# A change to a kernel

A Trainium2 kernel in Tile. Each change is traced through the code before it is run; then its result is given, and at the end why.

## The inputs

From the reference program:

~~~python
D_MODEL = 1024
BATCH = 1
SEQ = 2048
DEPTH = 1
MIX_WIDTH = D_MODEL
SSM_WIDTH = D_MODEL // 4
NSA_WIDTH = D_MODEL // 2
LRU_WIDTH = D_MODEL // 4
S5_GROUP = 16
S5_GROUPS = SSM_WIDTH // S5_GROUP
S5_STATE = 64
HEAD_DIM = 64
NSA_Q_HEADS = NSA_WIDTH // HEAD_DIM
NSA_KV_HEADS = 2
NSA_GQA = NSA_Q_HEADS // NSA_KV_HEADS
NSA_KV_WIDTH = NSA_KV_HEADS * HEAD_DIM
CMP_LEN = 32
CMP_STRIDE = 16
SEL_LEN = 64
SEL_TOPK = 8
WINDOW = 256
Q_BLOCK = 64
LRU_HEADS = 4
LRU_HEAD_DIM = LRU_WIDTH // LRU_HEADS
CONV_WIDTH = 4
LRU_C = 8.0
REL_BUCKETS = 32
REL_MAX_DIST = 128
D_FF = ((8 * D_MODEL // 3 + 255) // 256) * 256
IN_WIDTH = SSM_WIDTH + NSA_WIDTH + 6 * NSA_KV_WIDTH + 3 * NSA_Q_HEADS + 2 * LRU_WIDTH
NEG_INF = -1e9
FORCE_BONUS = 1e4
RMS_EPS = 1e-6
kernel_name = 'hymba_s5_nsa_rglru_trunk'
~~~

The reference program's inputs, by name, type and shape:

~~~text
x: float32 [1, 2048, 1024]
rel_bias_table: float32 [32, 8]
norm_mix: float32 [1, 1024]
w_in: float32 [1, 1024, 2072]
w_out: float32 [1, 1024, 1024]
s5_lam_re: float32 [1, 16, 64]
s5_lam_im: float32 [1, 16, 64]
s5_log_dt: float32 [1, 16]
s5_b_re: float32 [1, 16, 64, 16]
s5_b_im: float32 [1, 16, 64, 16]
s5_c_re: float32 [1, 16, 16, 64]
s5_c_im: float32 [1, 16, 16, 64]
s5_d: float32 [1, 256]
s5_w_glu: float32 [1, 256, 512]
nsa_pe_k: float32 [1, 32, 64]
nsa_w1_k: float32 [1, 2048, 64]
nsa_w2_k: float32 [1, 64, 64]
nsa_pe_v: float32 [1, 32, 64]
nsa_w1_v: float32 [1, 2048, 64]
nsa_w2_v: float32 [1, 64, 64]
lru_conv_w: float32 [1, 4, 256]
lru_conv_b: float32 [1, 256]
lru_w_a: float32 [1, 4, 64, 64]
lru_b_a: float32 [1, 256]
lru_w_x: float32 [1, 4, 64, 64]
lru_b_x: float32 [1, 256]
lru_lam: float32 [1, 256]
norm_ffn: float32 [1, 1024]
w_gate: float32 [1, 1024, 2816]
w_up: float32 [1, 1024, 2816]
w_down: float32 [1, 2816, 1024]
norm_final: float32 [1024]
~~~

## The kernel

This version passes the check below. Parts that the changes do not touch are left out, as marked.

~~~python
import bisect
import heapq
import math
from contextlib import ExitStack
import numpy as np
import concourse.bass as bass
import concourse.tile as tile
from concourse import mybir
F32 = mybir.dt.float32
F32R = mybir.dt.float32r
F16 = mybir.dt.float16
BF = mybir.dt.bfloat16
I32 = mybir.dt.int32
AF = mybir.ActivationFunctionType
OP = mybir.AluOpType
AX = mybir.AxisListType
PSUM = bass.MemoryType.PSUM
DRAM = bass.MemoryType.DRAM
T = 2048
D = 1024
KT = 8
FF = 22
EPS = 1e-6
BIG = float(2 ** 30)
RND = 12582912.0
GC = math.sqrt(2.0 / math.pi)
GA = 0.044715
TILES = ["lx0", "lg0", "lx1", "lg1", "u0", "u1", "kc", "vc", "ks", "kw", "q0", "q1", "q2", "q3"]
MM, DVE, ACT = 1 / 2400, 1 / 960, 1 / 1400
# ... lines 30 to 36 stand in the diff
    (1, ["u0", "u1", "lx0", "lg0", "lx1", "lg1", "kc", "vc", "ks", "kw", "q0", "q1", "q2", "q3"], True),
    (0, ["ks", "kw", "q0", "q1", "q2", "q3"], True),
]
class Side:
    def __init__(self):
        self.q, self.wait = [], 0
    def add(self, gen):
        self.q.append(gen)
    def step(self):
# ... lines 46 to 57 left out
class Ref:
    def __init__(self):
        self.v, self.users, self.old, self.kind = None, [], [], None
class Task:
    pass
class Plan:
    def __init__(self):
        self.tasks, self.rings = [], {}
    def new(self, ref, ring, bufs):
        r = self.rings.setdefault(ring, [])
        r.append(ref)
        ref.old += r[-1 - bufs:-bufs]
    def bank(self, ref, kind):
        ref.kind = kind
    def add(self, eng, cost, key, fn, deps=(), new=(), use=(), lat=None):
        t = Task()
        t.eng, t.cost, t.key, t.fn, t.n = eng, cost, key, fn, len(self.tasks)
        t.lat = LAT if lat is None else lat
        t.deps, t.new = list(deps), list(new)
        t.refs = set(new) | set(use)
        for r in t.refs:
# ... lines 79 to 84 stand in the diff
        for t in self.tasks:
            d = {x.n: x for x in t.deps}
            for r in t.new:
                for o in r.old:
                    d.update((x.n, x) for x in o.users)
                r.left = len(r.users)
            t.wait = len(d)
            t.bank = next((r for r in t.new if r.kind), None)
            for x in d.values():
                x.next.append(t)
# ... lines 95 to 101 stand in the diff
        while len(order) < len(self.tasks):
            while future and future[0][0] <= now:
                _, _, t, done = heapq.heappop(future)
                if done is None:
                    bisect.insort(ready[t.eng], (t.key, t.n, t))
# ... lines 107 to 114 stand in the diff
                    continue
                for c in h:
# ... lines 117 to 127 stand in the diff
                    free[e] = now + t.cost
                    heapq.heappush(future, (free[e], -1, None, ()))
                    mine = [r for r in t.refs if r.kind]
                    if mine:
# ... lines 132 to 138 stand in the diff
            if len(order) < len(self.tasks):
                now = max(now, future[0][0])
        for t in order:
            t.fn()
class K:
    def __init__(self, tc, io, out, ctx):
        self.tc, self.io, self.out, self.ctx = tc, io, out, ctx
        self.nc = nc = tc.nc
        self.V, self.S, self.G, self.PE = nc.vector, nc.scalar, nc.gpsimd, nc.tensor
        self.dma = nc.sync.dma_start
        self.dp = ctx.enter_context(tc.tile_pool(name="dram", bufs=1, space=DRAM))
        self.keep = ctx.enter_context(tc.tile_pool(name="keep", bufs=1))
        ctx.enter_context(tc.manual_schedule())
        d = lambda name, shape: self.dp.tile(shape, F32, name=name)
# ... lines 153 to 162 stand in the diff
        self.s5T = d("s5T", [128, 16, 128])
        self.ident = self.load("ident")
        self.gates = self.keep.tile([128, 16, 24], F32, name="gates")
        self.vmax = self.keep.tile([128, 2, 16], F32, name="vmax")
        self.ssq = self.keep.tile([128, 2, 16], F32, name="ssq")
        self.rstd = self.keep.tile([128, 2, 8], F32, name="rstd")
    def load(self, name, pool=None, **k):
        src = self.io[name]
        t = (pool or self.keep).tile(list(src.shape), F32, name=name, **k)
        self.dma(t, src)
        return t
    def act(self, o, i, f=AF.Copy, **k):
        return self.S.activation(o, i, f, **k)
    def ts(self, o, i, a, op0=OP.mult, b=None, op1=None, eng=None):
        eng = eng or self.V
        if op1 is None:
            return eng.tensor_scalar(o, i, a, None, op0=op0)
        return eng.tensor_scalar(o, i, a, b, op0=op0, op1=op1)
    def stt(self, o, a, s, b, op0, op1, eng=None, **k):
        return (eng or self.V).scalar_tensor_tensor(o, a, s, b, op0=op0, op1=op1, **k)
    def tt(self, o, a, b, op, eng=None):
        return (eng or self.V).tensor_tensor(o, a, b, op=op)
    def mm(self, o, l, r, start, stop):
        return self.PE.matmul(o, l, r, start=start, stop=stop)
    def rsqrt(self, pool, ms, k, scale, o=None):
# ... lines 188 to 194 left out
        for _ in range(3):
# ... lines 196 to 204 left out
    def turn(self, psum, x, hi, lo, c0):
# ... lines 206 to 213 left out
    def split(self, pool, raw, shape, name, bufs, heng=None, leng=None):
        hi = pool.tile(shape, F32R, name=name + "h", bufs=bufs)
        lo = pool.tile(shape, F32R, name=name + "l", bufs=bufs)
# ... lines 217 to 220 left out
        self.tt(lo, raw, hi.bitcast(F32), OP.subtract, eng=leng or self.G)
        return hi, lo
    def phase_a(self):
        tc, io = self.tc, self.io
        with ExitStack() as ctx:
            pool = ctx.enter_context(tc.tile_pool(name="pa", bufs=1))
            psum = ctx.enter_context(tc.tile_pool(name="pa_ps", bufs=1, space=PSUM))
# ... lines 228 to 366 left out
        self.dma(t, bass.AP(tensor=v.tensor, offset=v.offset, ap=[[0, 128], [1, v.shape[0]]]))
    def feat_unit(self, f, q, hq, w):
        pool, psum, c0 = self.pool, self.psum, 512 * q
# ... lines 370 to 386 left out
        elif f[0] == "u":
# ... lines 388 to 390 left out
            self.dma(self.uS[ct][:, :, 64 * q:64 * q + 64].rearrange("s p n -> p s n"), t)
            if ct == 1 and q == 3:
                self.s2.add(self.s5_main())
        elif f in ("kc", "vc"):
# ... lines 395 to 397 left out
            self.dma(self.kcS[i][:, :, 32 * q:32 * q + 32], t)
            if i == 1 and q == 3:
# ... lines 400 to 406 stand in the diff
            self.act(h, p, scale=sc)
            if f[0] == "q":
# ... lines 409 to 416 stand in the diff
            self.mm(p, lh[:, k], rl[:, k], False, False)
            self.mm(p, ll[:, k], rh[:, k], False, k == KT - 1)
            if hook and k % 2:
                hook()
    def tok_weights(self, wt, a, b):
        r = self.pool.tile([128, KT, 64], F32, name="wtraw")[:, :, :b - a]
        self.dma(r, self.io["wzt"][a // 64] if b - a == 64 else self.io["wzg"])
        def f():
            self.V.tensor_copy(wt[0][:, :, a:b], r)
            self.tt(wt[1][:, :, a:b], r, wt[0][:, :, a:b].bitcast(F32), OP.subtract, eng=self.G)
# ... lines 427 to 472 left out
        self.ex = self.small_exp(x, tl)
# ... lines 474 to 497 left out
    def gelu2(self, x, x2, th, o, eng=None):
        eng = eng or self.G
        self.tt(x2, x, x, OP.mult, eng=eng)
        self.ts(x2, x2, GA, OP.mult, 1.0, OP.add)
        self.tt(x2, x2, x, OP.mult, eng=eng)
        yield
        self.act(th, x2, AF.Tanh, scale=GC)
# ... lines 505 to 526 left out
        self.act(e, tr, AF.Exp, scale=c4[:, ct, 0:1])
        self.act(t2, tr, AF.Tanh, scale=c4[:, ct, 1:2])
# ... lines 529 to 535 left out
        self.act(t2, t2, AF.Sqrt, scale=-0.25)
# ... lines 537 to 548 left out
    def mix_out(self, i, q, y):
        hi = self.pool.tile([128, 512], F32R, name="stage", bufs=3)
        lo = self.pool.tile([128, 512], F32R, name="stage", bufs=3)
        self.act(hi, y)
        self.tt(lo, y, hi.bitcast(F32), OP.subtract, eng=self.G)
        for t, d in ((hi, self.mixS[0]), (lo, self.mixS[1])):
            self.dma(d[i, :, q * 512:(q + 1) * 512], t.bitcast(F32))
    def cmul(self, o, a, b, t, eng=None):
        self.tt(t[0], a[0], b[0], OP.mult, eng=eng)
        self.tt(t[1], a[1], b[1], OP.mult, eng=eng)
        self.tt(o[0], t[0], t[1], OP.subtract, eng=eng)
        self.tt(t[0], a[0], b[1], OP.mult, eng=eng)
        self.tt(t[1], a[1], b[0], OP.mult, eng=eng)
        self.tt(o[1], t[0], t[1], OP.add, eng=eng)
    def s5_prep(self):
        pool, psum, io = self.pool, self.psum, self.io
# ... lines 565 to 577 left out
        self.act(th, x, AF.Tanh, scale=0.5)
# ... lines 579 to 601 left out
        em, rc, mag, q, cm, sr = tl(), tl(), tl(), tl(), tl(), tl()
# ... lines 603 to 612 left out
        P = [pool.tile([128, 9, 8], F32, name=f"pw{i}") for i in range(2)]
# ... lines 614 to 619 left out
        den, t0, t1 = tl(), tl(), tl()
# ... lines 621 to 708 left out
    def s5_main(self):
        pool, psum = self.pool, self.psum
# ... lines 711 to 713 left out
        def get(j):
            U = pool.tile([128, 2, 256], F32, name="s5u", bufs=2)
            TL = pool.tile([128, 2, 128], F32, name="s5tl", bufs=2)
            c5 = pool.tile([128, 1056], F32, name="b4", bufs=2)
            self.dma(U, un[j // 4][:, 2 * (j % 4):2 * (j % 4) + 2])
            self.dma(c5, self.s5S[j])
            self.dma(TL, self.s5T[:, 2 * j:2 * j + 2])
            return U, TL, c5
        nxt = get(0)
        yield 6
        for j in range(8):
# ... lines 725 to 733 left out
            A, B = (self.w(n, 512, 2).rearrange("p (a b) -> p a b", a=2) for n in ("sA", "sB"))
# ... lines 735 to 743 left out
            A, B = (self.w(n, 512, 2).rearrange("p (a b) -> p a b", a=2) for n in ("sA", "sB"))
# ... lines 745 to 763 left out
        for q in range(4):
# ... lines 765 to 775 left out
            for m in range(2):
# ... lines 777 to 787 left out
                hi = pool.tile([128, 64, 8], F32R, name="stage", bufs=3)
                lo = pool.tile([128, 64, 8], F32R, name="stage", bufs=3)
# ... lines 790 to 795 left out
    def compress(self):
        pool, psum, io = self.pool, self.psum, self.io
        self.KC = self.keep.tile([128, 2, 128], F32R, name="KC")
        self.vcT = self.keep.tile([128, 128], F32, name="vcT")
        for i, n in enumerate("kv"):
            pe = self.load("pe_" + n, pool, tag="cpe")
            acc = psum.tile([128, 512], F32, name="cacc", bufs=1)[:, :127]
            tiles = {}
            def get(j):
                v = lambda k: self.w(f"l{k + j % 2}").rearrange("p (a b) -> p a b", b=128)
                tiles[j] = v(0), v(2)
                self.dma(tiles[j][0], io["w1_" + n][:, 4 * j:4 * j + 4])
                self.dma(tiles[j][1], self.kcS[i][:, 4 * (j % 4):4 * (j % 4) + 4])
            get(0)
            yield 3
            for j in range(8):
# ... lines 812 to 819 left out
                n0 = j // 4
# ... lines 821 to 832 left out
            else:
                for kv in range(2):
                    self.mm(po[:, 128 * kv:128 * kv + 128], w2[:, 128 * kv:128 * kv + 128], g, True, True)
                hi = self.w("l3", 256)
# ... lines 837 to 842 left out
    def phase_b(self, qts=range(16)):
        tc, io = self.tc, self.io
        with ExitStack() as ctx:
            pool = ctx.enter_context(tc.tile_pool(name="pb", bufs=1, reuse_waits="tile"))
            psum = ctx.enter_context(tc.tile_pool(name="pb_ps", bufs=1, space=PSUM, reuse_waits="tile"))
# ... lines 848 to 865 left out
    def attn_setup(self, gs):
        pool, psum, io, P = self.pool, self.psum, self.io, self.G
# ... lines 868 to 877 stand in the diff
        self.VV = [pool.tile([128, 16, 2, 128], F16, name=f"VV{b}") for b in range(2)]
        self.VC = pool.tile([128, 2, 128], F16, name="VC")
        self.Ft = self.load("ftab", pool)
        vm = pool.tile([128, 3], F32, name="vm")
        self.V.tensor_reduce(vm[:, 1:3], self.vmax, axis=AX.X, op=OP.max)
        self.V.tensor_reduce(vm[:, 0:1], self.vcT, axis=AX.X, op=OP.max, apply_absolute_value=True)
        pv = psum.tile([128, 512], F32, name="B0", bufs=1)
        self.PE.transpose(pv[:3, :128], vm, self.ident)
# ... lines 886 to 888 left out
        on3 = pool.tile([128, 4, 128], F32, name="Pc", bufs=1)[:3, 0]
# ... lines 890 to 907 left out
        self.Bc = pool.tile([128, 8, 16], F32, name="Bc")
        self.V.memset(self.Bc, BIG)
        self.V.tensor_copy(self.Bc[:, :, :15], self.Bw[:, :, 159:384:16])
        self.zero = pool.tile([128, 32], F32, name="zero")
        self.V.memset(self.zero, 0.0)
# ... lines 913 to 918 stand in the diff
        for n in range(12):
            r = Ref()
            name, key = ("mix0", "mix1", "xh")[n % 3], n - 5
            plan.new(r, name, 1)
            ld, sp, k, to = (self.v_load, self.v_split, n, self.vjob) if n < 4 else (self.wo_load, self.wo_split, n - 4, self.wjob)
            def load(r=r, name=name, ld=ld, k=k):
                r.v = self.pool.tile([128, D], F32, name=name, bufs=1)
                ld(r.v, k)
            a = plan.add("SP", .5, key, load, new=[r], lat=3)
# ... lines 928 to 953 left out
    def bias_rows(self):
# ... lines 955 to 958 left out
        for h in range(8):
# ... lines 960 to 963 left out
            self.dma(self.rS[:, h], R)
            yield 2
    def skew(self, rs):
        a = rs[:, :, :]
        return bass.AP(tensor=a.tensor, offset=a.offset + 127, ap=[[8 * 512 - 1, 128], [512, 8], [1, 384]])
# ... lines 969 to 987 stand in the diff
        n = 8 * qt + 8
# ... lines 989 to 998 stand in the diff
        plan.new(pc, "pc", 2)
        def qk():
            ps.v = self.bank(ps).rearrange("p (a b) -> p a b", a=4)
            o = ps.v[:, :, :n]
            q1, qb = q.v
            for h in range(4):
                self.PE.matmul(o[:, h], q1[:, h], self.KC[:64, kv, :n], start=h == 0, stop=False, skip_group_check=True)
            for h in range(4):
# ... lines 1007 to 1026 stand in the diff
            for h in range(4):
                self.PE.transpose(pt.v[:n, h], Pc.v[:, h, :n], self.ident)
        plan.bank(pt, "M2")
# ... lines 1030 to 1040 stand in the diff
        G["nbd"] = []
        if qt < 4:
            return
        rc, acc, mm8 = (Ref() for _ in range(3))
# ... lines 1045 to 1084 stand in the diff
        qt, kv = G["g"]
        pool, psum, plan = self.pool, self.psum, self.plan
        hh = 4 * kv + h
# ... lines 1088 to 1099 stand in the diff
        def blocks(x):
            return x.rearrange("p (b k) -> p b k", k=64)
        c, prev, done = 0, [], {}
        for bi, (br, lo, hi) in enumerate(banks):
            n = hi - lo + 1
            ps = Ref()
            plan.bank(ps, "S")
            key = i - 1.5 + .5 * bi / len(banks)
            def qk(ps=ps, br=br, lo=lo, n=n):
                ps.v = self.bank(ps)
                o = ps.v[:, :128 * n]
                ks = slice(128 * lo, 128 * (lo + n))
                q1, qb = q.v
                self.mm(o, q1[:, h], self.KB[br][:64, kv, ks], True, False)
# ... lines 1114 to 1130 stand in the diff
                            sel.v[:, 2 * lo:2 * lo + 2 * far, None].to_broadcast([128, 2 * far, 64]), acc, first)
                    if not first:
                        return
                    if qt >= 4:
                        add(P.v[:, c + m:c + m + 128], ps.v[:, m:m + 128], nbt.v[:, h], acc, not far)
                        add(P.v[:, c + m + 128:c + m + 256], ps.v[:, m + 128:m + 256], self.Bw[:, hh, 256:], acc, False)
                    else:
# ... lines 1138 to 1144 stand in the diff
        m = min(C, W + 1024)
# ... lines 1146 to 1154 stand in the diff
        G.setdefault("exps", []).extend(exps)
        n = len(tiles)
        groups = [(a, min(n, a + 4)) for a in range(0, n, 4)]
        first = {0: min(j for j, t in enumerate(tiles) if t[0] == 0), 1: 0}
        last = {b: max(j for j, t in enumerate(tiles) if t[0] == b) for b in range(2)}
        reg = {0: 1, 1: 2}
        plan.bank(O, "O")
        pc = G["pc"]
        def cmp():
# ... lines 1164 to 1166 left out
            self.mm(O.v[:, 0, 64:], pc.v[1][:c, h], self.VC[:c, kv, 64:], False, True)
        chain = [plan.add("PE", 200 * MM, i + .05, cmp, G["pcd"], new=[O], use=[pc])]
        for gi, (a, z) in enumerate(groups):
            k = z - a
            pt, ph, pl = Ref(), Ref(), Ref()
            plan.bank(pt, "T")
            plan.new(ph, "pth", 3)
            plan.new(pl, "ptl", 3)
            key = i + .9 * gi / len(groups)
# ... lines 1176 to 1188 stand in the diff
                    o = O.v[:, reg[b]]
                    v = self.VV[b][:, kt, kv]
# ... lines 1191 to 1199 stand in the diff
            plan.new(G["O"], "Osb", OSB)
        def out():
# ... lines 1202 to 1208 stand in the diff
        pool, plan = self.pool, self.plan
        den, O, key = G["den"], G["O"], G["i"] + 4
# ... lines 1211 to 1225 stand in the diff
        def fin():
            mt.v = pool.tile([128, 4, 64], F32, name="mt", bufs=2)
            self.tt(mt.v, o()[:, :, 0, :64], o()[:, :, 0, 64:], OP.add, eng=self.G)
        a = plan.add("Pool", 2.75, key + .1, mul, [a] + G["outs"], use=[sc, O])
        for b in (1, 2):
            a = plan.add("Pool", 1.25, key + .1, lambda b=b: self.tt(o()[:, :, 0], o()[:, :, 0], o()[:, :, b], OP.add, eng=self.G),
                         [a], use=[O])
        a = plan.add("Pool", .7, key + .1, fin, [a], new=[mt], use=[O])
        self.mts = [(mt, a)] if kv == 0 else self.mts + [(mt, a)]
    def w_out_tile(self, qt, i):
        plan, pool, psum, mts = self.plan, self.pool, self.psum, self.mts
        t = slice(qt * 128, qt * 128 + 128)
        mix, xh, pt = Ref(), Ref(), Ref()
# ... lines 1239 to 1254 stand in the diff
        xl = plan.add("SP", .5, i - .5, xload, new=[xh], lat=3)
        plan.bank(pt, "T")
        def turn():
            pt.v = self.bank(pt).rearrange("p (a b) -> p a b", a=4)
            for kv in range(2):
# ... lines 1260 to 1271 stand in the diff
            d = slice(512 * dh, 512 * dh + 512)
# ... lines 1273 to 1279 stand in the diff
                    self.mm(ps.v, mix.v[0][:, k], self.wo[0][:, k, d], n == 0, False)
                    self.mm(ps.v, mix.v[0][:, k], self.wo[1][:, k, d], False, False)
                    self.mm(ps.v, mix.v[1][:, k], self.wo[0][:, k, d], False, n == KT - 1)
# ... lines 1283 to 1294 stand in the diff
                self.row_scales(0)
        plan.add("ACT", .1, key + 8, store, adds, use=[xh], lat=2.5)
    def phase_c(self):
        tc, io = self.tc, self.io
        with ExitStack() as ctx:
            pool = ctx.enter_context(tc.tile_pool(name="pc", bufs=1, reuse_waits="tile"))
            psum = ctx.enter_context(tc.tile_pool(name="pc_ps", bufs=1, space=PSUM, reuse_waits="tile"))
            self.pool, self.psum = pool, psum
            hq, xs, gu, wd, wr, gt, acc, raw = {}, {}, {}, {}, {}, {}, {}, {}
# ... lines 1304 to 1332 left out
            def unit(half, f, q, hook=None):
# ... lines 1334 to 1341 left out
                hi = pool.tile([128, 512], F32R, name="gh", bufs=5)
                lo = pool.tile([128, 512], F32R, name="gl", bufs=5)
# ... lines 1344 to 1346 left out
            def piece(half, gi, t, dh):
# ... lines 1348 to 1350 left out
                for f in (2 * gi, 2 * gi + 1):
                    h, lo = (x[:, c] for x in gt[f, q])
# ... lines 1353 to 1372 left out
            def accload(i):
                acc[i] = pool.tile([128, D], F32, name="acc", bufs=8)
# ... lines 1375 to 1394 left out
            for half in range(2):
                qa, qb, b = 2 * half, 2 * half + 1, NU * half
                for gi in range(11):
                    for j in range(2):
                        f = 2 * gi + j
                        if half == 0 and f == 0:
                            steps = iter([fn for i in range(4, 8) for fn in (lambda i=i: xnorm(i), lambda i=i: xturn(i))])
# ... lines 1402 to 1446 left out
def host(inputs):
# ... lines 1448 to 1451 left out
    col = {"u": 0, "q": 256, "kc": 768, "vc": 896, "ks": 1024, "vs": 1152, "kw": 1280, "vw": 1408, "g": 1536,
# ... lines 1453 to 1483 left out
    o["ident"] = np.eye(128, dtype=f)
    for n in "kv":
        w1 = np.zeros((128, 32, 128), f)
        w2 = np.zeros((128, 128), f)
        for h in range(2):
            s = slice(64 * h, 64 * h + 64)
            w1[s, :, s] = a["nsa_w1_" + n][0].reshape(32, 64, 64).transpose(1, 0, 2)
            w2[s, s] = a["nsa_w2_" + n][0]
        if n == "k":
# ... lines 1493 to 1499 stand in the diff
    o["norm_ffn"] = a["norm_ffn"][0]
    o["norm_final"] = a["norm_final"]
    o["tab"] = np.concatenate([a["rel_bias_table"], np.ones((32, 8), f)], axis=0)
# ... lines 1503 to 1507 left out
    oh[32, (dist < 0) | (dist >= 256)] = BIG
# ... lines 1509 to 1522 left out
def kernel(**inputs):
# ... lines 1524 to 1527 left out
    for n, v in host(inputs).items():
        arrays[f"in_{n}"] = v
        io[n] = nc.dram_tensor(f"in_{n}", v.shape, mybir.dt.from_np(v.dtype), kind="ExternalInput").ap()
# ... lines 1531 to 1535 left out
~~~

## The check

Each version is built for the chip and then run in the instruction-level simulator with its race detector on. The run must end, and the outputs must be finite and agree with the reference within bounds. A version can fail by a data race, a semaphore race, a deadlock, NaN or inf, wrong values, a read of memory that it has not written, or a refusal by the build. The simulator fills memory that was never written with NaN and refuses most reads of bytes that still belong to an earlier tile. Tile gives a tile its slot at its first write; tiles of one tag take their slots in the order in which the code first writes them, while other ready work may be reordered; a deadlock over slots is found when the kernel is built. The race detector takes semaphore waits and drains, with what follows from them, as order. Queue order serves between TensorE's matmuls and transposes, except in the row-tile case below; on another engine it does not order a compute instruction's write after an earlier compute instruction's read, whatever the distance. It also counts as data races, when nothing orders them, two engines on one PSUM bank and 32-partition quadrant, reads included; two matmuls from different row tiles of one tiling mode into one bank and quadrant; and two Pool instructions in which different Q7 cores both read or both write the same 16 partitions, the cores being counted from each operand's start partition. A wait on an engine's compute instruction covers its earlier compute instructions. Most reads of SBUF or PSUM bytes last written under another tensor's name are refused, padding included.

## Change 1, to the kernel above

~~~diff
--- before.py
+++ after.py
@@ -30,7 +30,11 @@
 TR = 0.112
 OSB = 2
 NB = 1
+NPS = 5
+STG = 2
+OFF = (True, True, 0)
 LAT = 0.25
+OWN = {"PE": 0.0, "ACT": 0.0, "SP": 0.0, "DVE": 0.13, "Pool": 0.1}
 BANKS = {"S": 4, "T": 3, "O": 2, "M1": 2, "M2": 1}
 PASSES = [
     (0, ["lx0", "lg0", "lx1", "lg1", "u0", "u1", "kc", "vc"], False),
@@ -79,6 +83,11 @@
             r.users.append(t)
         self.tasks.append(t)
         return t
+    def chain(self, eng, key, steps, deps, **k):
+        for n, (cost, fn) in enumerate(steps):
+            deps = [self.add(eng, cost, key, fn, deps, **k)]
+            k["use"], k["new"] = set(k.get("use", ())) | set(k.get("new", ())), ()
+        return deps[0]
     def run(self):
         for t in self.tasks:
             t.next, t.ready = [], 0.0
@@ -95,7 +104,8 @@
         order = []
         free = {t.eng: 0.0 for t in self.tasks}
         ready = {t.eng: [] for t in self.tasks}
-        banks, held = list(range(8)), {k: 0 for k in BANKS}
+        banks = {"B": list(range(8)), "stg": list(range(STG))}
+        held = {k: 0 for k in BANKS}
         future = [(0.0, t.n, t, None) for t in self.tasks if not t.wait]
         heapq.heapify(future)
         now = 0.0
@@ -107,8 +117,10 @@
                     continue
                 for r in done:
                     r.left -= 1
-                    if not r.left:
-                        banks.append(r.bank)
+                    if not r.left and r.kind == "stg":
+                        banks["stg"].append(r.bank)
+                    elif not r.left:
+                        banks["B"].append(r.bank)
                         held[r.kind] -= 1
             for e, h in ready.items():
                 if free[e] > now:
@@ -117,11 +129,16 @@
                     t = c[2]
                     if t.bank:
                         k = t.bank.kind
-                        spare = len(banks) - sum(1 for x in BANKS if x != k and not held[x])
-                        if spare <= 0 or held[k] >= BANKS[k]:
-                            continue
-                        t.bank.bank = banks.pop(0)
-                        held[k] += 1
+                        if k == "stg":
+                            if not banks[k]:
+                                continue
+                            t.bank.bank = banks[k].pop(0)
+                        else:
+                            spare = len(banks["B"]) - sum(1 for x in BANKS if x != k and not held[x])
+                            if spare <= 0 or held[k] >= BANKS[k]:
+                                continue
+                            t.bank.bank = banks["B"].pop(0)
+                            held[k] += 1
                     h.remove(c)
                     order.append(t)
                     t.start = now
@@ -132,7 +149,7 @@
                         heapq.heappush(future, (free[e] + LAT, t.n, t, mine))
                     for x in t.next:
                         x.wait -= 1
-                        x.ready = max(x.ready, free[e] + (t.lat if x.eng != e or t.lat > LAT else 0.0))
+                        x.ready = max(x.ready, free[e] + (t.lat if x.eng != e or t.lat > LAT else OWN[e]))
                         if not x.wait:
                             heapq.heappush(future, (x.ready, x.n, x, None))
                     break
@@ -153,10 +170,10 @@
         self.uS = [d(f"uS{i}", [8, 128, 256]) for i in range(2)]
         self.yS = [d(f"yS{i}", [8, 128, 256]) for i in range(2)]
         self.kcS = [d(f"kcS{i}", [128, 16, 128]) for i in range(2)]
-        self.kS = [[d(f"kS{b}{p}", [128, T]) for p in range(2)] for b in range(2)]
-        self.qS = [d(f"qS{p}", [512, T]) for p in range(2)]
+        self.kS = [d(f"kS{b}", [2, 2, 64, T]) for b in range(2)]
+        self.qS = d("qS", [8, 2, 64, T])
         self.vS = d("vS", [T, 256])
-        self.mixS = [d(f"mixS{p}", [4, 128, T]) for p in range(2)]
+        self.mixS = d("mixS", [2, 4, 128, T])
         self.hS = [d(f"hS{i}", [128, D]) for i in range(16)]
         self.rS = d("rS", [128, 8, 512])
         self.s5S = d("s5S", [8, 128, 1056])
@@ -400,7 +417,10 @@
                 self.s1.add(self.bias_rows())
                 self.s1.add(self.compress())
         else:
-            dst = [x[int(f[1]) * 128:(int(f[1]) + 1) * 128] for x in self.qS] if f[0] == "q" else self.kS["sw".index(f[1])]
+            if f[0] == "q":
+                dst = [self.qS[2 * int(f[1]):2 * int(f[1]) + 2, p] for p in (1, 0)]
+            else:
+                dst = [self.kS["sw".index(f[1])][:, p] for p in range(2)]
             sc = -0.125 if f[0] == "q" else 1.0
             h = pool.tile([128, 512], F32R, name="stage", bufs=3)
             lo = pool.tile([128, 512], F32R, name="stage", bufs=3)
@@ -409,8 +429,8 @@
                 self.stt(lo, p, sc, h.bitcast(F32), OP.mult, OP.subtract)
             else:
                 self.tt(lo, p, h.bitcast(F32), OP.subtract)
-            self.dma(dst[0][:, c0:c0 + 512], h.bitcast(F32))
-            self.dma(dst[1][:, c0:c0 + 512], lo.bitcast(F32))
+            self.dma(dst[0][:, :, c0:c0 + 512], h.bitcast(F32))
+            self.dma(dst[1][:, :, c0:c0 + 512], lo.bitcast(F32))
     def mm3(self, p, lh, ll, rh, rl, hook=None):
         for k in range(KT):
             self.mm(p, lh[:, k], rh[:, k], k == 0, False)
@@ -868,10 +888,7 @@
         self.KB = [pool.tile([128, 2, T], F32R, name=f"KB{b}") for b in range(2)]
         def keys(a, z):
             for b in (1, 0):
-                for kv in range(2):
-                    for p in range(2):
-                        P.dma_start(self.KB[b][64 * p:64 * p + 64, kv, a:z],
-                                    self.kS[b][p][64 * kv:64 * kv + 64, a:z].bitcast(F32R))
+                P.dma_start(self.KB[b][:, :, a:z], self.kS[b].bitcast(F32R)[:, :, :, a:z].rearrange("v p d t -> (p d) v t"))
         keys(0, 512)
         self.Bw = pool.tile([128, 8, 384], F32, name="Bw")
         self.dma(self.Bw, self.skew(self.rS))
@@ -913,6 +930,23 @@
         self.wo = [pool.tile([128, KT, D], F32R, name=f"wo{p}") for p in range(2)]
     def bank(self, ref):
         return self.psum.tile([128, 512], F32, name=f"B{ref.bank}", bufs=1)
+    def off(self):
+        self.turn_n = getattr(self, "turn_n", 0) + 1
+        return int(self.turn_n * OFF[2]) > int((self.turn_n - 1) * OFF[2])
+    def low(self, key, src, n, hi, lo, scale, deps, use, new=(), pool=True):
+        plan = self.plan
+        if not pool:
+            f = lambda: self.stt(lo(), src(), scale, hi(), OP.mult, OP.subtract)
+            return plan.add("DVE", .07 + n * DVE, key, f, deps, new=new, use=use)
+        s = Ref()
+        plan.bank(s, "stg")
+        def copy():
+            s.v = self.pool.tile([128, 512], F32, name=f"stg{s.bank}", bufs=1)
+            self.act(s.v[:, :n].rearrange("p (a b) -> p a b", b=128), src(), scale=scale)
+        def sub():
+            self.tt(lo(), s.v[:, :n].rearrange("p (a b) -> p a b", b=128), hi(), OP.subtract, eng=self.G)
+        a = plan.add("ACT", .106 + n * ACT, key, copy, deps, new=[s], use=use)
+        return plan.add("Pool", .1 + n * .0022, key, sub, [a], new=new, use=set(use) | {s})
     def plan_jobs(self):
         plan = self.plan
         self.vjob, self.wjob = [], []
@@ -969,19 +1003,20 @@
     def load_q(self, G):
         qt, kv = G["g"]
         t = slice(qt * 128, qt * 128 + 128)
-        hi, lo = (x.bitcast(F32R).rearrange("(h d) t -> d h t", h=8)[:, 4 * kv:4 * kv + 4, t] for x in self.qS)
+        src = self.qS.bitcast(F32R)[4 * kv:4 * kv + 4, :, :, t].rearrange("h c d t -> (c d) h t")
         d = self.G.dma_start
         G["q"] = q = Ref()
         plan, key = self.plan, G["i"] - 7
+        G["den"] = den = Ref()
         plan.new(q, "Q", 2)
+        plan.new(den, "den", 3)
         def first():
             q.v = (self.pool.tile([64, 4, 128], F32R, name="Q1", bufs=2),
                    self.pool.tile([128, 4, 128], F32R, name="QB", bufs=2))
-            d(q.v[0], hi)
-        G["ql"] = [plan.add("Pool", 1.05, key, first, new=[q], lat=2.2)]
-        for p, src in ((0, lo), (1, hi)):
-            G["ql"].append(plan.add("Pool", 1.05, key, lambda p=p, src=src: d(q.v[1][64 * p:64 * p + 64], src),
-                                    G["ql"][:1], use=[q], lat=2.2))
+            den.v = self.pool.tile([128, 4, 4], F32, name="den", bufs=3)
+            d(q.v[0], src[64:])
+        G["ql"] = [plan.add("Pool", 1.05, key, first, new=[q, den], lat=2.2)]
+        G["ql"].append(plan.add("Pool", 1.08, key, lambda: d(q.v[1], src), G["ql"][:1], use=[q], lat=2.2))
     def cmp_stage(self, G):
         qt, kv = G["g"]
         pool, psum, plan = self.pool, self.psum, self.plan
@@ -989,10 +1024,9 @@
         nb = 2 * qt + 2
         key = G["i"] - 5
         q = G["q"]
-        den, ps, mn, Pc, pt = (Ref() for _ in range(5))
-        G["den"] = den
+        den = G["den"]
+        ps, mn, Pc, pt = (Ref() for _ in range(4))
         pc = G["pc"] = Ref()
-        plan.new(den, "den", 3)
         plan.bank(ps, "M2")
         plan.new(mn, "mnc", 2)
         plan.new(Pc, "Pc", 1)
@@ -1007,20 +1041,20 @@
                 self.PE.matmul(o[:, h], qb[:, h], self.KC[:, kv, :n], start=False, stop=h == 3, skip_group_check=True)
         a = plan.add("PE", 8 * n * 1.1 * MM, key, qk, G["ql"], new=[ps], use=[q])
         n0 = max(0, n - 16)
+        def edge():
+            o = ps.v[:, :, n0:n]
+            self.tt(o, o, self.Bc[:, 4 * kv:4 * kv + 4, 16 - n + n0:], OP.add)
         def least():
-            o = ps.v[:, :, :n]
-            self.tt(o[:, :, n0:], o[:, :, n0:], self.Bc[:, 4 * kv:4 * kv + 4, 16 - n + n0:], OP.add)
             mn.v = pool.tile([128, 4], F32, name="mnc", bufs=2)
-            self.V.tensor_reduce(mn.v, o, axis=AX.X, op=OP.min)
-            self.ts(mn.v, mn.v, BIG / 2, OP.min)
-        a = plan.add("DVE", .3 + 4 * n * DVE, key + .2, least, [a], new=[mn], use=[ps])
+            self.V.tensor_reduce(mn.v, ps.v[:, :, :n], axis=AX.X, op=OP.min)
+        steps = [(.13, edge), (.07 + 4 * n * DVE, least), (.07, lambda: self.ts(mn.v, mn.v, BIG / 2, OP.min))]
+        a = plan.chain("DVE", key + .2, steps, [a], new=[mn], use=[ps])
         def ex(h):
             if h == 0:
-                den.v = pool.tile([128, 4, 4], F32, name="den", bufs=3)
                 Pc.v = pool.tile([128, 4, 128], F32, name="Pc", bufs=1)
             self.act(Pc.v[:, h, :n], ps.v[:, h, :n], AF.Exp, scale=-1.0, bias=mn.v[:, h:h + 1], accum_out=den.v[:, h, 0:1])
         for h in range(4):
-            a = plan.add("ACT", .245 + n * ACT, key + .4, lambda h=h: ex(h), [a], new=[den, Pc] if h == 0 else [],
+            a = plan.add("ACT", .245 + n * ACT, key + .4, lambda h=h: ex(h), [a], new=[Pc] if h == 0 else [],
                          use=[ps, mn, den, Pc])
         def turn():
             pt.v = self.bank(pt).rearrange("p (a b) -> p a b", a=4)
@@ -1030,11 +1064,9 @@
         b = plan.add("PE", 4 * TR, key + 1, turn, [a], new=[pt], use=[Pc])
         def hi():
             pc.v = [pool.tile([128, 4, 128], F16, name=f"pc{p}", bufs=2) for p in range(2)]
-            self.act(pc.v[0][:n], pt.v[:n], scale=2.0 ** 14)
-        def lo():
-            self.stt(pc.v[1][:n], pt.v[:n], 2.0 ** 14, pc.v[0][:n], OP.mult, OP.subtract)
+            self.act(pc.v[0], pt.v, scale=2.0 ** 14)
         b = plan.add("ACT", .5, key + 1.5, hi, [b], new=[pc], use=[pt])
-        G["pcd"] = [plan.add("DVE", .62, key + 1.7, lo, [b], use=[pc, pt])]
+        G["pcd"] = [self.low(key + 1.7, lambda: pt.v, 512, lambda: pc.v[0], lambda: pc.v[1], 2.0 ** 14, [b], [pc, pt], pool=OFF[0])]
         sel, nbt = G["sel"], G["nb"] = Ref(), Ref()
         sel.v = self.zero
         G["seld"] = []
@@ -1045,40 +1077,44 @@
         plan.new(acc, "acc", 1)
         plan.new(sel, "sel", 2)
         plan.new(nbt, "nb", NB)
-        def one():
+        def rc0():
             rc.v = pool.tile([128, 4], F32, name="rc", bufs=1)
             self.ts(rc.v, den.v[:, :, 0], 1e-30, OP.max)
-            self.V.reciprocal(rc.v, rc.v)
+        def acc0():
             acc.v = pool.tile([128, 132], F32, name="acc", bufs=1)
             self.V.memset(acc.v[:, :1], 0.0)
             self.ts(acc.v[:, 1:n + 1], Pc.v[:, 0, :n], rc.v[:, 0:1])
-        def more():
+        def more(h):
             o = acc.v[:, 1:n + 1]
-            for h in range(1, 4):
-                self.stt(o, Pc.v[:, h, :n], rc.v[:, h:h + 1], o, OP.mult, OP.add)
-        def score():
-            im, sc, m8 = mm8.v = [pool.tile([128, k], F32, name=nm, bufs=1) for k, nm in ((32, "im"), (32, "sc"), (8, "m8"))]
-            im, sc = im[:, :nb], sc[:, :nb]
-            self.V.tensor_reduce(im, acc.v[:, :4 * nb].rearrange("p (b f) -> p b f", f=4), axis=AX.X, op=OP.add)
+            self.stt(o, Pc.v[:, h, :n], rc.v[:, h:h + 1], o, OP.mult, OP.add)
+        def im0():
+            mm8.v = [pool.tile([128, k], F32, name=nm, bufs=1) for k, nm in ((32, "im"), (32, "sc"), (8, "m8"))]
+            self.V.tensor_reduce(mm8.v[0][:, :nb], acc.v[:, :4 * nb].rearrange("p (b f) -> p b f", f=4), axis=AX.X, op=OP.add)
+        def im1():
+            im = mm8.v[0][:, :nb]
             self.tt(im, im, acc.v[:, 4:4 * nb + 4:4], OP.add)
-            self.tt(sc, im, self.Ft[:, 30 - 2 * qt:30 - 2 * qt + nb], OP.add)
+        def sc0():
+            im, sc, _ = mm8.v
+            self.tt(sc[:, :nb], im[:, :nb], self.Ft[:, 30 - 2 * qt:30 - 2 * qt + nb], OP.add)
             self.ts(sc[:, 0:1], im[:, 0:1], 1e4, OP.add)
         def best():
+            self.V.max(mm8.v[2], mm8.v[1][:, :nb])
+        def drop():
             im, sc, m8 = mm8.v
-            im, sc = im[:, :nb], sc[:, :nb]
-            self.V.max(m8, sc)
-            self.V.match_replace(im, m8, sc, -3e38)
+            self.V.match_replace(im[:, :nb], m8, sc[:, :nb], -3e38)
+        def sel0():
             sel.v = pool.tile([128, 32], F32, name="sel", bufs=2)
-            self.ts(sel.v[:, :nb], im, -1e30, OP.is_gt, BIG, OP.mult)
+            self.ts(sel.v[:, :nb], mm8.v[0][:, :nb], -1e30, OP.is_gt, BIG, OP.mult)
         def near():
             nbt.v = pool.tile([128, 4, 128], F32, name="nb", bufs=NB)
             self.tt(nbt.v.rearrange("p h (b k) -> p h b k", b=2),
                     self.Bw[:, 4 * kv:4 * kv + 4, 128:256].rearrange("p h (b k) -> p h b k", b=2),
                     sel.v[:, None, 2 * qt - 2:2 * qt, None].to_broadcast([128, 4, 2, 64]), OP.add, eng=self.G)
-        a = plan.add("DVE", .8, key + .9, one, [a], new=[acc], use=[Pc, den])
-        a = plan.add("DVE", .6, key + 1, more, [a], use=[acc, Pc])
-        a = plan.add("DVE", .9, key + 1.1, score, [a], use=[acc])
-        a = plan.add("DVE", .7, key + 1.2, best, [a], new=[sel])
+        steps = [(.07, rc0), (.095, lambda: self.V.reciprocal(rc.v, rc.v)), (.2, acc0)]
+        steps += [(.07 + n * .0016, lambda h=h: more(h)) for h in range(1, 4)]
+        steps += [(.16, im0), (.09, im1), (.15, sc0), (.09, best), (.09, drop)]
+        a = plan.chain("DVE", key + 1, steps, [a], new=[acc], use=[Pc, den])
+        a = plan.add("DVE", .08, key + 1, sel0, [a], new=[sel], use=[acc])
         G["seld"] = [a]
         G["nbd"] = [plan.add("Pool", 1.3, key + 1.3, near, [a], new=[nbt], use=[sel])]
     def head(self, G, h, i):
@@ -1088,12 +1124,13 @@
         q, sel, nbt, den = G["q"], G["sel"], G["nb"], G["den"]
         nw = min(3, qt + 1)
         W = 128 * nw
-        P, mn, O = Ref(), Ref(), Ref()
-        plan.new(P, "P", 3)
+        mn, O, Ps = Ref(), Ref(), [Ref() for _ in range(2 + qt // 8)]
+        for k, P in enumerate(Ps):
+            plan.new(P, "Ps" if k else "Pw", NPS if k else 3)
+        at = lambda c: (Ps[0], c) if c < W else (Ps[1 + (c - W) // 1024], (c - W) % 1024)
         plan.new(mn, "mn", 4)
         tiles = [(1, qt - nw + 1 + j) for j in range(nw)]
         banks = [(1, qt - nw + 1, qt)] + [(0, max(0, qt - 4 * b - 3), qt - 4 * b) for b in range((qt + 4) // 4)]
-        mine = [P, mn]
         def add(o, x, b, acc, first):
             self.V.tensor_tensor_reduce(out=o, in0=x, in1=b, scale=1.0, scalar=3e38 if first else acc, op0=OP.add, op1=OP.min,
                                         accum_out=acc)
@@ -1114,17 +1151,19 @@
                 self.mm(o, qb[:, h], self.KB[br][:, kv, ks], False, True)
             a = plan.add("PE", 2 * 128 * n * MM, key, qk, G["ql"], new=[ps], use=[q])
             def win(ps=ps):
-                P.v = pool.tile([128, 19 * 128], F32, name="P", bufs=3)
+                Ps[0].v = pool.tile([128, 384], F32, name="Pw", bufs=3)
                 mn.v = pool.tile([128, 2], F32, name="mn", bufs=4)
-                add(P.v[:, :W], ps.v[:, :W], self.Bw[:, hh, 384 - W:], mn.v[:, 1:2], True)
+                add(Ps[0].v[:, :W], ps.v[:, :W], self.Bw[:, hh, 384 - W:], mn.v[:, 1:2], True)
             if bi == 0:
-                prev = [plan.add("DVE", .07 + W * DVE, key + .1, win, [a], new=mine, use=[ps])]
+                prev = [plan.add("DVE", .07 + W * DVE, key + .1, win, [a], new=[Ps[0], mn], use=[ps])]
                 done[1] = prev
             else:
                 far = (hi + 1 if bi > 1 else max(lo, qt - 1)) - lo
                 m = 128 * far
                 x = min(256, 128 * n - m)
-                def rest(ps=ps, lo=lo, far=far, m=m, x=x, c=c, first=bi == 1):
+                def rest(ps=ps, lo=lo, far=far, m=m, x=x, P=at(c)[0], c=at(c)[1], first=bi == 1):
+                    if c == 0:
+                        P.v = pool.tile([128, 1024], F32, name="Ps", bufs=NPS)
                     acc = mn.v[:, 0:1]
                     if far:
                         add(blocks(P.v[:, c:c + m]), blocks(ps.v[:, :m]),
@@ -1138,7 +1177,7 @@
                         add(P.v[:, c + m:c + m + x], ps.v[:, m:m + x], self.Bw[:, hh, 384 - x:], acc, not far)
                 cost = .13 + 128 * n * DVE + ((.26 if qt >= 4 else .13) if bi == 1 and far else 0)
                 prev = [plan.add("DVE", cost, key + .1, rest, [a] + prev + G["seld"] + (G["nbd"] if bi == 1 else []),
-                                 use=[ps, P, mn, sel, nbt])]
+                                 new=[at(c)[0]] if at(c)[1] == 0 else [], use=[ps, at(c)[0], mn, sel, nbt])]
                 tiles += [(0, kt) for kt in range(lo, hi + 1)]
             c += 128 * n
         C = c
@@ -1146,9 +1185,9 @@
         exps = []
         ed = {}
         for k, (a, z, j, col) in enumerate([(0, W, 1, 2), (W, m, 0, 1)] + ([(m, C, 0, 3)] if m < C else [])):
-            f = lambda a=a, z=z, j=j, col=col: self.act(P.v[:, a:z], P.v[:, a:z], AF.Exp, scale=-1.0, bias=mn.v[:, j:j + 1],
-                                                       accum_out=den.v[:, h, col:col + 1])
-            t = plan.add("ACT", .31 + (z - a) * ACT, i - .7 + .1 * k, f, done[1] if k == 0 else prev, use=[P, mn, den])
+            def f(P=at(a)[0], w=z - a, j=j, col=col):
+                self.act(P.v[:, :w], P.v[:, :w], AF.Exp, scale=-1.0, bias=mn.v[:, j:j + 1], accum_out=den.v[:, h, col:col + 1])
+            t = plan.add("ACT", .31 + (z - a) * ACT, i - .7 + .1 * k, f, done[1] if k == 0 else prev, use=[at(a)[0], mn, den])
             exps.append(t)
             for x in range(a, z, 128):
                 ed[x // 128] = t
@@ -1176,13 +1215,15 @@
             def turn(a=a, z=z, pt=pt):
                 pt.v = self.bank(pt).rearrange("p (a b) -> p a b", a=4)
                 for j in range(a, z):
-                    self.PE.transpose(pt.v[:, j - a], P.v[:, 128 * j:128 * j + 128], self.ident)
+                    P, c = at(128 * j)
+                    self.PE.transpose(pt.v[:, j - a], P.v[:, c:c + 128], self.ident)
             def hi(k=k, pt=pt, ph=ph):
                 ph.v = pool.tile([128, 4, 128], F16, name="pth", bufs=3)
                 self.act(ph.v[:, :k], pt.v[:, :k], scale=2.0 ** 14)
-            def lo(k=k, pt=pt, ph=ph, pl=pl):
-                pl.v = pool.tile([128, 4, 128], F16, name="ptl", bufs=3)
-                self.stt(pl.v[:, :k], pt.v[:, :k], 2.0 ** 14, ph.v[:, :k], OP.mult, OP.subtract)
+            def low(k=k, pl=pl):
+                if pl.v is None:
+                    pl.v = pool.tile([128, 4, 128], F16, name="ptl", bufs=3)
+                return pl.v[:, :k]
             def av(a=a, z=z, ph=ph, pl=pl):
                 for j in range(a, z):
                     b, kt = tiles[j]
@@ -1191,9 +1232,10 @@
                     self.mm(o, ph.v[:, j - a], v, j == first[b], False)
                     self.mm(o[:, 64:], pl.v[:, j - a], v[:, 64:], False, j == last[b])
             vd = [self.vjob[tiles[j][1] // 4] for j in range(a, z)]
-            t = plan.add("PE", k * TR, key, turn, [ed[j] for j in range(a, z)], new=[pt], use=[P])
+            t = plan.add("PE", k * TR, key, turn, [ed[j] for j in range(a, z)], new=[pt], use=[at(128 * j)[0] for j in range(a, z)])
             e = plan.add("ACT", .106 + 128 * k * ACT, key + .05, hi, [t], new=[ph], use=[pt])
-            e = plan.add("DVE", .07 + 128 * k * DVE, key + .1, lo, [e, t], new=[pl], use=[pt, ph])
+            e = self.low(key + .1, lambda k=k, pt=pt: pt.v[:, :k], 128 * k, lambda k=k, ph=ph: ph.v[:, :k], low, 2.0 ** 14,
+                         [e], [pt, ph], [pl], self.off())
             chain.append(plan.add("PE", k * 200 * MM, key + .2, av, [e] + chain[-1:] + vd, use=[ph, pl, O]))
         if h == 0:
             G["O"] = Ref()
@@ -1202,7 +1244,7 @@
             if h == 0:
                 G["O"].v = pool.tile([128, 4, 384], F32, name="Osb", bufs=OSB)
             self.act(G["O"].v[:, h], O.v.rearrange("p a b -> p (a b)"))
-        G.setdefault("outs", []).append(plan.add("ACT", .4, i + 1.2, out, chain[-1:], new=[G["O"]] if h == 0 else [],
+        G.setdefault("outs", []).append(plan.add("ACT", .4, i + 1.2, out, chain[-1:] + G.get("outs", [])[:1], new=[G["O"]] if h == 0 else [],
                                                  use=[O, G["O"]]))
     def group_out(self, G):
         qt, kv = G["g"]
@@ -1211,15 +1253,16 @@
         sc, mt = Ref(), Ref()
         plan.new(sc, "scl", 1)
         plan.new(mt, "mt", 2)
-        def scales():
-            d = den.v
+        def most():
+            self.ts(den.v[:, :, 0], den.v[:, :, 0], 1e-30, OP.max)
             if qt >= 8:
-                self.tt(d[:, :, 1], d[:, :, 1], d[:, :, 3], OP.add)
-            self.ts(d[:, :, 0], d[:, :, 0], 1e-30, OP.max)
+                self.tt(den.v[:, :, 1], den.v[:, :, 1], den.v[:, :, 3], OP.add)
+        def inv():
             sc.v = pool.tile([128, 4, 3], F32, name="scl", bufs=1)
-            self.V.reciprocal(sc.v, d[:, :, :3])
+            self.V.reciprocal(sc.v, den.v[:, :, :3])
+        def gate():
             self.tt(sc.v, sc.v, self.gates[:, qt, 12 * kv:12 * kv + 12].rearrange("p (h b) -> p h b", b=3), OP.mult)
-        a = plan.add("DVE", .8, key, scales, G["exps"], new=[sc], use=[den])
+        a = plan.chain("DVE", key, [(.15, most), (.145, inv), (.08, gate)], G["exps"], new=[sc], use=[den])
         o = lambda: O.v.rearrange("p h (b c) -> p h b c", b=3)
         def mul():
             self.tt(o(), o(), sc.v[:, :, :, None].to_broadcast([128, 4, 3, 128]), OP.mult, eng=self.G)
@@ -1239,16 +1282,14 @@
         for p in range(2):
             plan.new(mix, f"mix{p}", 1)
         plan.new(xh, "xh", 1)
+        def load(p):
+            if p == 0:
+                mix.v = [pool.tile([128, 8, 128], F32R, name=f"mix{p}", bufs=1) for p in range(2)]
+            self.G.dma_start(mix.v[p][:, :4], self.mixS[p].bitcast(F32R).rearrange("k p t -> p k t")[:, :, t])
         loads = []
-        def load(p, z):
-            if p == 0 and z == 0:
-                mix.v = [pool.tile([128, 8, 128], F32R, name=f"mix{p}", bufs=1) for p in range(2)]
-            src = self.mixS[p].bitcast(F32R).rearrange("k p t -> p k t")
-            self.G.dma_start(mix.v[p][:, 6 * z:6 * z + 2], src[:, 2 * z:2 * z + 2, t])
         for p in range(2):
-            for z in range(2):
-                loads.append(plan.add("Pool", 1.05, i - .5, lambda p=p, z=z: load(p, z), loads[:1],
-                                      new=[] if loads else [mix], use=[mix], lat=2.2))
+            loads.append(plan.add("Pool", 1.08, i - .5, lambda p=p: load(p), loads[:1], new=[] if p else [mix],
+                                  use=[mix], lat=2.2))
         def xload():
             xh.v = pool.tile([128, D], F32, name="xh", bufs=1)
             self.dma(xh.v, self.io["x"][qt * 128:(qt + 1) * 128, :])
@@ -1260,12 +1301,10 @@
                 for j in range(2):
                     self.PE.transpose(pt.v[:, 2 * kv + j], mts[kv][0].v[:, 2 * j:2 * j + 2].rearrange("p a b -> p (a b)"),
                                       self.ident)
-        def lo():
-            self.tt(mix.v[1][:, 2:6], pt.v, mix.v[0][:, 2:6].bitcast(F32), OP.subtract)
         key = i + 1
         a = plan.add("PE", 4 * TR, key, turn, [m[1] for m in mts], new=[pt], use=[m[0] for m in mts])
-        a = plan.add("ACT", .52, key + .1, lambda: self.act(mix.v[0][:, 2:6], pt.v), [a] + loads[:1], use=[pt, mix])
-        a = plan.add("DVE", .62, key + .2, lo, [a], use=[pt, mix])
+        a = plan.add("ACT", .52, key + .1, lambda: self.act(mix.v[0][:, 4:], pt.v), [a] + loads[:1], use=[pt, mix])
+        a = self.low(key + .2, lambda: pt.v, 512, lambda: mix.v[0][:, 4:].bitcast(F32), lambda: mix.v[1][:, 4:], 1.0, [a], [pt, mix], pool=OFF[1])
         step = 0
         adds = []
         for dh in range(2):
@@ -1273,7 +1312,7 @@
             ps = Ref()
             plan.bank(ps, "M1")
             chain = []
-            for n, k in enumerate((0, 1, 6, 7, 2, 3, 4, 5)):
+            for n, k in enumerate(range(KT)):
                 def f(n=n, k=k, d=d, ps=ps):
                     if n == 0:
                         ps.v = self.bank(ps)
@@ -1283,12 +1322,18 @@
                 chain = [plan.add("PE", 3 * 512 * MM, key + .4 + .4 * step, f, chain + (loads if n < 4 else [a]) + [self.wjob[k]],
                                   new=[ps] if n == 0 else [], use=[ps, mix])]
                 step += 1
-            def f(d=d, ps=ps):
-                self.tt(xh.v[:, d], xh.v[:, d], ps.v, OP.add)
-            adds.append(plan.add("DVE", .65, key + .4 + .4 * step, f, chain + [xl], use=[xh, ps]))
-            def sq(dh=dh, ps=ps, d=d):
-                self.act(ps.v, xh.v[:, d], AF.Square, accum_out=self.ssq[:, dh, qt:qt + 1])
-            adds.append(plan.add("ACT", .62, key + .5 + .4 * step, sq, adds[-1:], use=[xh, ps]))
+            sg = Ref()
+            plan.bank(sg, "stg")
+            def copy(ps=ps, sg=sg):
+                sg.v = pool.tile([128, 512], F32, name=f"stg{sg.bank}", bufs=1)
+                self.act(sg.v, ps.v)
+            def plus(d=d, sg=sg):
+                self.tt(xh.v[:, d], xh.v[:, d], sg.v, OP.add, eng=self.G)
+            def sq(dh=dh, sg=sg, d=d):
+                self.act(sg.v, xh.v[:, d], AF.Square, accum_out=self.ssq[:, dh, qt:qt + 1])
+            e = plan.add("ACT", .47, key + .4 + .4 * step, copy, chain, new=[sg], use=[ps])
+            e = plan.add("Pool", 1.23, key + .4 + .4 * step, plus, [e, xl], use=[xh, sg])
+            adds.append(plan.add("ACT", .7, key + .5 + .4 * step, sq, [e], use=[xh, sg]))
         def store():
             self.S.dma_start(self.hS[qt], xh.v)
             if qt == 9:
@@ -1493,7 +1538,7 @@
             w2 = np.concatenate([w2[:, s] for s in (slice(0, 64), slice(0, 64), slice(64, 128), slice(64, 128))], axis=1)
         o["w1_" + n], o["w2_" + n] = w1, w2
         o["pe_" + n] = np.concatenate([a["nsa_pe_" + n][0].T] * 2, axis=0)
-    o["wo"] = a["w_out"][0].reshape(KT, 128, D).transpose(1, 0, 2)
+    o["wo"] = a["w_out"][0].reshape(KT, 128, D)[[0, 1, 6, 7, 2, 3, 4, 5]].transpose(1, 0, 2)
     gu = [a[n][0].reshape(KT, 128, FF, 128).transpose(2, 1, 0, 3) for n in ("w_gate", "w_up")]
     o["wgu"] = np.stack(gu, axis=1)
     o["wd"] = a["w_down"][0].reshape(FF, 128, D)
~~~

### Trace

1. Hunks in order.
- Constants `NPS = 5`, `STG = 2`, `OFF`, `OWN`; `Plan.chain`; the planner gains a free list `banks["stg"]`. These decide issue order and tags only.
- DRAM: `kS[b]` becomes [2,2,64,T], `qS` [8,2,64,T], `mixS` [2,4,128,T]; `feat_unit` writes the new views.
- `keys`: one DMA per branch into `KB[b]`.
- `off`, `low`: ACT copy of a PSUM bank into SBUF tag `stg0`/`stg1`, then a Pool subtract.
- `load_q`: one DMA for `QB`; `den` is created here.
- `cmp_stage`: DVE steps split; `hi` reads all of `pt.v` instead of `[:n]`; the low part goes through `low`.
- `head`: `P` splits into `Pw` [128,384] and `Ps` [128,1024]; `at`; `low` with `self.off()`.
- `group_out`: `scales` split in three.
- `w_out_tile`: `mix` slots reordered, PSUM add moved to ACT copy plus Pool add; host permutes `wo`.

2. Does the q layout round-trip? `dst = [qS[2f:2f+2, p] for p in (1, 0)]` puts hi at c=1 and lo at c=0. The read `"h c d t -> (c d) h t"` gives rows 0-63 lo and rows 64-127 hi, as the old pair `((0, lo), (1, hi))` did. `src[64:]` is hi for `Q1`. Stride of c is 64·T and of d is T, so `(c d)` merges. For f = q3, heads 6 and 7 are written; `load_q` with kv=1 reads heads 4 to 7. The store pairs [2,64,512] in DRAM with [128,512] in SBUF: 65536 elements on both sides, same order, with the split on the DRAM side. Consistent.

3. Keys: `kS[b][:, p]` is indexed [kv, p, d, t]; `"v p d t -> (p d) v t"` puts part p on partitions 64p to 64p+63 and kv on dim 1, which equals the old `KB[b][64*p:64*p+64, kv]`. Source and destination are both F32R and the queue is GpSimd, where casts are allowed.

4. `mixS` as one tensor: `mix_out` uses `self.mixS[0]`, `self.mixS[1]`, each still [4,128,T]. Old slots: 0,1 from mixS 0,1; 6,7 from mixS 2,3; 2 to 5 attention. New slots: 0 to 3 from mixS, 4 to 7 attention. Host order `[0,1,6,7,2,3,4,5]` gives new slot 2 the old row block 6 and new slot 4 the old block 2. The dependency `loads if n < 4 else [a]` matches k<4 loaded and k≥4 computed. Values agree.

5. `cmp_stage`, who writes `pt.v`? The tile is fresh: `pt.v = self.bank(pt)` is a new [128,512] PSUM tile under tag `B{bank}`. Its only writer is `self.PE.transpose(pt.v[:n, h], Pc.v[:, h, :n], self.ident)`, which covers partitions 0 to n-1, with `n = 8 * qt + 8`. By hand: qt=0, n=8; qt=7, n=64; qt=14, n=120; qt=15, n=128.

6. Who reads it? Before: `self.act(pc.v[0][:n], pt.v[:n], ...)`. After: `self.act(pc.v[0], pt.v, scale=2.0 ** 14)`, all 128 partitions. At qt=0 partitions 8 to 127, all 2 KiB of each, were not written under this tile. Could another instruction fill them? The task carries `deps [b]` with b the `turn` task, and no memset of `pt` stands between `turn` and `hi`; the printed lines from `turn` to `hi` are continuous. The Trainium skill, "PSUM — Partial Sum Buffer", states that `first_mm` clears written-bits and leaves data alone, and that inactive partitions of a written quadrant keep their data, so the transposes do not write those rows.

7. What do those rows hold? The bank is one of B0 to B7, handed out by the planner. `attn_setup` already uses `B0` as `pv`, phase A used PSUM through `pa_ps`, and score tiles write whole banks. The bytes are therefore either an earlier tile's or never written. In both cases the read in `hi` is a read of memory this tile has not written. It happens for every qt from 0 to 14, both kv, on any schedule; only qt=15 is clean. `copy` in `low` (`OFF[0]` true) repeats the same read through `src = lambda: pt.v` with n=512, after `hi`. The consumer in `cmp` reads only `pc.v[1][:c, h]`, which would hide the garbage in the output, but the refusal falls on the read itself.

8. Can the build stop first on operands? `sub` runs on GpSimd with `s.v`, `hi()` and `lo()` all in SBUF, so the ban on PSUM is kept: F32 minus F16 into F16 in `cmp_stage`, F32 minus bitcast F32 into F32R in `w_out_tile`, the latter form matching `split`. `plus` reads `xh.v` and `sg.v`, both SBUF. All operands start at partition 0, so each Q7 core stays on its own 16 partitions. An F16 output on GpSimd `tensor_tensor` is new; the Trainium skill does not say it is refused.

9. `off()`: `OFF[2] = 0` makes `int(0) > int(0)` false, so `head` takes the DVE branch, `stt(lo(), src(), scale, hi(), ...)`, with one PSUM input and `[:, :k]` slices, after `[e]`, the ACT read of the same bank.

10. `at`: qt=0 has W=128, banks (1,0,0),(0,0,0), Ps of length 2, c=128 maps to (Ps[1],0). qt=7: W=384, two selection banks of 512, offsets 0 and 512 in Ps[1]. qt=8: three banks 512, 512, 128; c=1408 maps to (Ps[2],0), length 3. qt=15: four banks fill Ps[1] and Ps[2] to 1024. The exps start at 0, W and `m = min(C, W + 1024)`, each at offset 0 of its tile, with width equal to what `win` or `rest` wrote. The indices hold.

11. Space per partition: old `P` 3×9728 = 29184 B; new 3×1536 + 5×4096 + 2×2048 = 29184 B. No growth.

12. Slots: `stg` refs are released when `copy`/`sub`, or `copy`/`plus`/`sq`, are done, and a new tile of the tag is written only by a later task in the order. `den` is created in `first` but first written by `ex(0)`; `plan.new(den, "den", 3)` makes `first` wait in the plan for the users three groups back, so a slot is free in issue order. `Ps` with 5 slots needs at most 2 per head. No cycle shows. `rc` and `mm8` have no Ref; the chain holds `acc` (ring 1) through `sel0`, which keeps their uses apart.

13. Order: `sq` overwrites `sg.v` on ACT after `plus` read it on Pool, and it reads `xh.v[:, d]` that `plus` wrote, so the tile dependency supplies a wait. `store` reads `xh.v` after both `sq`. `most` reads `den[:, :, 3]` only for qt ≥ 8, where the third exp writes it.

14. Weighing: layouts, indices, space and slots close. A build refusal of the new DMA patterns or the F16 Pool output is possible but not shown by any printed line. The read of `pt.v` partitions n to 127 in `hi` is certain on every schedule, at the first compressed stage with qt < 15. The forecast is a refused read of unwritten or stale PSUM, ahead of any NaN in outputs.

Verdict before the run: it reads memory that it has not written, or goes out of bounds (chance of passing: 8 in 100).

### Result

The version read memory that it had not written, or went out of bounds.

~~~text
RuntimeError: Attempt to read data for psum tensor B4_4826 (id: 226) accessed memory that's potentially conflicting with
  - lps_3237 (line 995, 
~~~

## Trying a fix

Steps 6 and 7 found this. `B4_4826` would be the tile `pt.v`, read in full by `hi`; line 995 belongs to `lps_3237`, and the message is cut there. The repair limits `hi`, `copy` and `sub` to the `n` transposed partitions.

~~~diff
--- before.py
+++ after.py
@@ -934,5 +934,5 @@
         self.turn_n = getattr(self, "turn_n", 0) + 1
         return int(self.turn_n * OFF[2]) > int((self.turn_n - 1) * OFF[2])
-    def low(self, key, src, n, hi, lo, scale, deps, use, new=(), pool=True):
+    def low(self, key, src, n, hi, lo, scale, deps, use, new=(), pool=True, rows=128):
         plan = self.plan
         if not pool:
@@ -943,7 +943,7 @@
         def copy():
             s.v = self.pool.tile([128, 512], F32, name=f"stg{s.bank}", bufs=1)
-            self.act(s.v[:, :n].rearrange("p (a b) -> p a b", b=128), src(), scale=scale)
+            self.act(s.v[:rows, :n].rearrange("p (a b) -> p a b", b=128), src(), scale=scale)
         def sub():
-            self.tt(lo(), s.v[:, :n].rearrange("p (a b) -> p a b", b=128), hi(), OP.subtract, eng=self.G)
+            self.tt(lo(), s.v[:rows, :n].rearrange("p (a b) -> p a b", b=128), hi(), OP.subtract, eng=self.G)
         a = plan.add("ACT", .106 + n * ACT, key, copy, deps, new=[s], use=use)
         return plan.add("Pool", .1 + n * .0022, key, sub, [a], new=new, use=set(use) | {s})
@@ -1065,7 +1065,8 @@
         def hi():
             pc.v = [pool.tile([128, 4, 128], F16, name=f"pc{p}", bufs=2) for p in range(2)]
-            self.act(pc.v[0], pt.v, scale=2.0 ** 14)
+            self.act(pc.v[0][:n], pt.v[:n], scale=2.0 ** 14)
         b = plan.add("ACT", .5, key + 1.5, hi, [b], new=[pc], use=[pt])
-        G["pcd"] = [self.low(key + 1.7, lambda: pt.v, 512, lambda: pc.v[0], lambda: pc.v[1], 2.0 ** 14, [b], [pc, pt], pool=OFF[0])]
+        G["pcd"] = [self.low(key + 1.7, lambda: pt.v[:n], 512, lambda: pc.v[0][:n], lambda: pc.v[1][:n], 2.0 ** 14, [b], [pc, pt],
+                             pool=OFF[0], rows=n)]
         sel, nbt = G["sel"], G["nb"] = Ref(), Ref()
         sel.v = self.zero
~~~

The transposes write partitions 0 to `n - 1` and all 512 columns, so every read of `pt.v`, `pc.v[0]` and `s.v` now falls on written bytes. The other callers keep 128 rows. All operands still start at partition 0, tile sizes and tags are unchanged, and the Pool path remains. The remaining risk is a later race or wrong value that the early stop hid; the layouts and slots give no sign of one. Chance of passing: 82 in 100.

The patched version passed the check.

The run confirms that the narrowed reads of `pt.v` and `s.v` remove the refusal and that no second fault stood behind it in the simulator; the patched version was not run on a chip. It cures the fault, adds no order and gives up nothing: the ACT copy and Pool subtract stay. The forecast's "every read" of `pc.v[0]` rests partly on left-out lines of `cmp`. No other printed place needs mending.

## Why change 1 failed

The rule is the checker's: most reads of bytes last written under another tensor's name are refused, padding included. Before the change, the `[:n]` slices in both `hi` and `lo` kept the reads inside what `turn` had written.

Likely only the checker objects: ACT and Pool work per partition, the stale values stay in rows n and above of `pc`, and the printed consumer reads `pc.v[1][:c, h]`. The line that sets `c` is left out; `c` cannot exceed n, since the passing versions write only `[:n]`.

The trace in hindsight. Steps 5 to 7 decided it. The message settles step 7's alternative: the bytes belonged to an earlier tile.

Step 1 is false in "These decide issue order and tags only": `OFF` also chooses between the DVE path and the ACT copy with Pool subtract, and `NPS` sets the slots of `Ps`. Step 12 is false in "`rc` and `mm8` have no Ref": `rc, acc, mm8 = (Ref() for _ in range(3))` makes all three, but only `acc` gets a ring by `plan.new`. The conclusion survives, since `sel0` still holds `acc` by `use=[acc]`. Its "first written by `ex(0)`" is not forced by the plan: the window's exp also writes `den` and waits only for `done[1]`. Step 7's "reads only `pc.v[1][:c, h]`" rested on left-out lines of `cmp`. Its "score tiles write whole banks" is false as stated: `o = ps.v[:, :128 * n]` fills a bank only for n=4, and the window tile has n of at most 3; the conclusion does not need it. The doubts of steps 8 and 14, the F16 Pool output and the new DMA patterns, are settled for the build and simulator: the patched version keeps both. The recount of 29184 B holds.

To carry over. When a change drops a partition slice such as `[:n]` from a read, or routes a tile through a shared helper that assumes 128 rows, compare the rows read with the rows the writer covers at the smallest loop value. A consumer that ignores the extra rows does not make the read of a fresh PSUM tile acceptable to the check.
